# A change to a kernel

A Trainium2 kernel in Tile. Each change is traced through the code before it is run; then its result is given, and at the end why.

## The inputs

From the reference program:

~~~python
D_MODEL = 1024
BATCH = 1
SEQ = 2048
DEPTH = 1
CHUNK = 64
N_META = 16
D_MIX = D_MODEL
HEAD_DIM = 64
LRU_WIDTH = D_MIX // 4
LRU_HEADS = LRU_WIDTH // HEAD_DIM
CONV_A = 4
LRU_C = 8.0
FOX_WIDTH = D_MIX // 2
FOX_HEADS = FOX_WIDTH // HEAD_DIM
Q_BLOCK = 128
RWKV_WIDTH = D_MIX - LRU_WIDTH - FOX_WIDTH
RWKV_HEADS = RWKV_WIDTH // HEAD_DIM
W_RANK = 64
A_RANK = 64
G_RANK = 128
V_RANK = 32
GN_EPS = 64e-5
A_COLS = 2 * LRU_WIDTH
B_COLS = 3 * FOX_WIDTH + FOX_HEADS
C_COLS = 3 * RWKV_WIDTH + W_RANK + A_RANK + G_RANK
D_IN = A_COLS + B_COLS + C_COLS
C_SPLITS = (RWKV_WIDTH, 2 * RWKV_WIDTH, 3 * RWKV_WIDTH, 3 * RWKV_WIDTH + W_RANK, 3 * RWKV_WIDTH + W_RANK + A_RANK)
D_FF = 2816
CONV_F = 3
EPS = 1e-6
kernel_name = "hybrid_lru_fox_rwkv7_stream_block"
~~~

The reference program's inputs, by name, type and shape:

~~~text
x: float32 [1, 2048, 1024]
meta_tokens: float32 [16, 1024]
norm_mix_pre: float32 [1, 1024]
norm_mix_post: float32 [1, 1024]
norm_ffn_pre: float32 [1, 1024]
norm_ffn_post: float32 [1, 1024]
w_in: float32 [1, 1024, 3080]
w_out: float32 [1, 1024, 1024]
lru_conv_w: float32 [1, 4, 256]
lru_conv_b: float32 [1, 256]
lru_gate_a_w: float32 [1, 4, 64, 64]
lru_gate_a_b: float32 [1, 256]
lru_gate_x_w: float32 [1, 4, 64, 64]
lru_gate_x_b: float32 [1, 256]
lru_lambda: float32 [1, 256]
fox_f_bias: float32 [1, 8]
rwkv_mu: float32 [1, 1024]
rwkv_w0: float32 [1, 256]
rwkv_w_up: float32 [1, 64, 256]
rwkv_a0: float32 [1, 256]
rwkv_a_up: float32 [1, 64, 256]
rwkv_g_up: float32 [1, 128, 256]
rwkv_v0: float32 [0, 256]
rwkv_v_down: float32 [0, 256, 32]
rwkv_v_up: float32 [0, 32, 256]
rwkv_k_k: float32 [1, 256]
rwkv_k_a: float32 [1, 256]
rwkv_r_k: float32 [1, 4, 64]
rwkv_ln_w: float32 [1, 256]
rwkv_ln_b: float32 [1, 256]
ffn_up: float32 [1, 1024, 5632]
ffn_conv: float32 [1, 3, 5632]
ffn_down: float32 [1, 2816, 1024]
~~~

## The kernel

This version passes the check below. Parts that the changes do not touch are left out, as marked.

~~~python
from contextlib import ExitStack, nullcontext
import concourse.bass as bass
import concourse.tile as tile
from concourse import mybir
from concourse.masks import make_identity
from concourse._compat import with_exitstack
F32 = mybir.dt.float32
F32R = mybir.dt.float32r
BF16 = mybir.dt.bfloat16
I32 = mybir.dt.int32
AF = mybir.ActivationFunctionType
ALU = mybir.AluOpType
# ... lines 13 to 15 left out
P = 128
D = 1024
KD = D // P
META = 16
SEQ = 2048
# ... lines 21 to 26 left out
NFF = FF // P
class Core:
    def __init__(self, tc, ctx):
# ... lines 30 to 34 left out
        self.const = ctx.enter_context(tc.tile_pool(name="const", bufs=1))
# ... lines 36 to 38 left out
        self.root = self.apart = False
        self.turns = 0
    def n(self, s):
        self.uid += 1
        return f"{s}_{self.uid}"
    def evac(self, out, src):
        self.flip ^= 1
        if self.flip:
            self.acted = self.nc.scalar.activation(out, src, AF.Copy)
        else:
            self.nc.vector.tensor_copy(out, src)
# ... lines 50 to 55 left out
def rsqrt(nc, y, x, t, each=None):
    stt = nc.vector.scalar_tensor_tensor
    nc.vector.tensor_scalar(y.bitcast(I32), x.bitcast(I32), -0.5, RSQRT_SEED, op0=ALU.mult, op1=ALU.add)
    for i in range(3):
        stt(t, y, -0.5, y, op0=ALU.mult, op1=ALU.mult)
        nc.vector.tensor_tensor(t, t, x, op=ALU.mult)
        if each is not None and i == 2:
# ... lines 63 to 66 left out
def rstd_from(nc, v, ss, width, apart=False):
# ... lines 68 to 72 left out
    for _ in range(3):
# ... lines 74 to 80 left out
def rstd_root(core, v, sums, width):
    nc = core.nc
    ms, y = v[:, 0:1], v[:, 2:3]
    nc.vector.tensor_scalar(ms, sums[1], 1.0 / width, EPS, op0=ALU.mult, op1=ALU.add)
    nc.scalar.activation(y, sums[0], AF.Sqrt, scale=1.0 / width, bias=ms)
    nc.vector.reciprocal(y, y)
    return y
def rstd_of(core, v, src, width, junk):
    ss = v[:, 4:5]
    if core.root:
        half = width // 2
        sums = ss, v[:, 5:6]
        for i, acc in enumerate(sums):
            cs = slice(half * i, half * i + half)
            core.nc.scalar.activation(junk[:, cs], src[:, cs], AF.Square, accum_out=acc)
        return rstd_root(core, v, sums, width)
    core.nc.scalar.activation(junk, src, AF.Square, accum_out=ss)
    return rstd_from(core.nc, v, ss, width, core.apart)
def norm_transpose(core, pools, psum, src, rows, gain, pieces, after=nullcontext):
    nc = core.nc
    xt = pools["nt"].tile([P, D], F32, tag="nt_x", name=core.n("xt"))
    nc.sync.dma_start(xt[:rows], src)
    junk = pools["st"].tile([P, D], BF16, tag="stv", name=core.n("xj"))
    v = pools["nt"].tile([P, 6], F32, tag="rs", name=core.n("rs"))
    with after():
        rs = rstd_of(core, v[:rows], xt[:rows], D, junk[:rows])
    nc.vector.scalar_tensor_tensor(xt[:rows], xt[:rows], rs, gain[:rows], op0=ALU.mult, op1=ALU.mult)
    transpose_split(core, psum, xt, rows, pieces)
def transpose_split(core, psum, xt, rows, pieces):
    nc = core.nc
    for k0 in range(0, KD, 4):
        ps = psum.tile([P, 4, P], F32, tag="mm", name=core.n("pst"))
# ... lines 113 to 117 left out
        for hi, lo, c, r0, n in pieces:
            ds_, ss_ = slice(c, c + n), slice(r0, r0 + n)
            nc.scalar.activation(hi[:, ks, ds_], ps[:, :, ss_], AF.Copy)
            nc.vector.tensor_tensor(lo[:, ks, ds_], ps[:, :, ss_], hi[:, ks, ds_], op=ALU.subtract)
def split_load(core, pool, raws, src, shape, tag):
    hi = pool.tile(shape, F32R, tag=tag + "h", name=core.n(tag + "h"))
    lo = pool.tile(shape, F32R, tag=tag + "l", name=core.n(tag + "l"))
    load_parts(core, raws, src, hi[:], lo[:])
    return hi, lo
def load_parts(core, raws, src, hi, lo, behind=()):
    pool, tag, bufs = raws
    raw = pool.tile(list(hi.shape), F32, tag=tag, name=core.n("raw"), bufs=bufs)
    core.loaded = core.nc.sync.dma_start(raw[:], src)
    with ExitStack() as order:
        for ins in behind:
            order.enter_context(core.tc.issue_after(ins.ins))
        core.rounded = core.nc.scalar.activation(hi, raw[:], AF.Copy)
    core.nc.vector.tensor_tensor(lo, raw[:], hi, op=ALU.subtract)
def mm3(nc, out, ah, al, bh, bl, first, last, more=False):
    nc.tensor.matmul(out, ah, bh, start=first, stop=False, skip_group_check=more)
    nc.tensor.matmul(out, ah, bl, start=False, stop=False, skip_group_check=more)
    nc.tensor.matmul(out, al, bh, start=False, stop=last, skip_group_check=more)
def w_in_tokens(part):
    tiles = [(0, META)] + [(META + P * i, P) for i in range(SEQ // P)]
    cuts = ((0, 4, 7), (7, 10, 13), (13, 15, 17))[part]
    return [tiles[a:e] for a, e in zip(cuts, cuts[1:])]
def w_in_norm(core, pools, psum, x, meta, gain, part):
    blocks = []
    for b, tl in enumerate(w_in_tokens(part)):
        t0 = tl[0][0]
        n = sum(r for _, r in tl)
# ... lines 149 to 166 stand in the diff
        pl, tags = (pools["nt"], ("nt_x", "nt_x")) if core.turns % 4 > 1 else (pools["w"], ("wh", "wl"))
        pair = [pl.tile([P, KD, P], F32R, tag=tag, name=core.n(s)) for s, tag in zip(("wh", "wl"), tags)]
    for t, kept in zip(pair, w_in_kept(scr, c0)):
        t = t[:].rearrange("p k c -> p (k c)").bitcast(F32)
        core.loaded = core.nc.sync.dma_start(*((kept, t) if part == 0 else (t, kept)))
    return pair
def w_in_step(core, pools, psum, weights, block, kind, c0, scr):
    nc = core.nc
    wh, wl = weights
    st = pools["st"]
    t0, n, tl, hi, lo = block
    ps = psum.tile([P, 512], F32, tag="mm", name=core.n("psp"))
    for k in range(KD):
        mm3(nc, ps[:, :n], wh[:, k], wl[:, k], hi[:, k], lo[:, k], k == 0, k == KD - 1)
    if kind in ("q", "k"):
        sc = 0.125 if kind == "q" else 1.0
        r0 = c0 - (512 if kind == "q" else 1024)
        oh = st.tile([P, 400], F32R, tag="sth", name=core.n("sth"))
        ol = st.tile([P, 400], F32R, tag="stl", name=core.n("stl"))
        core.acted = nc.scalar.activation(oh[:, :n], ps[:, :n], AF.Copy, scale=sc)
        nc.vector.scalar_tensor_tensor(ol[:, :n], ps[:, :n], sc, oh[:, :n], op0=ALU.mult, op1=ALU.subtract)
        nc.sync.dma_start(scr[kind + "h"][r0 : r0 + P, t0 : t0 + n], oh[:, :n].bitcast(F32))
        nc.sync.dma_start(scr[kind + "l"][r0 : r0 + P, t0 : t0 + n], ol[:, :n].bitcast(F32))
# ... lines 190 to 192 left out
    if kind != "v":
        r0 = c0 if kind == "a" else c0 - 2056 + A_ROWS
        nc.sync.dma_start(scr["p"][r0 : r0 + P, PAD + t0 : PAD + t0 + n], o[:, :n])
        return
    def turn():
        r0 = c0 - 1536
        pt = psum.tile([P, 4, P], F32, tag="mm", name=core.n("psv"))
        for i, (s, rows) in enumerate(tl):
            nc.tensor.transpose(pt[:rows, i], o[:, s - t0 : s - t0 + rows], core.ident[:])
        ot = st.tile([P, 4, P], F32, tag="stv", name=core.n("stv"))
        i0 = 0
        if tl[0][1] < P:
            s, rows = tl[0]
            core.evac(ot[:rows, 0], pt[:rows, 0])
            nc.sync.dma_start(scr["v"][s : s + rows, r0 : r0 + P], ot[:rows, 0])
            i0 = 1
        m = len(tl)
        core.evac(ot[:, i0:m], pt[:, i0:m])
        s = tl[i0][0]
        nc.sync.dma_start(
            scr["v"][s : s + P * (m - i0), r0 : r0 + P].rearrange("(j p) c -> p j c", p=P), ot[:, i0:m]
        )
    return turn
# ... lines 216 to 222 stand in the diff
        nc.sync.dma_start(raw[:], w_in[:, c0 : c0 + 8].rearrange("(k p) c -> p k c", p=P))
        nc.vector.memset(w[:].bitcast(F32), 0.0)
        nc.scalar.activation(w[:, :, 0:8], raw[:], AF.Copy)
        nc.vector.tensor_tensor(w[:, :, 32:40], raw[:], w[:, :, 0:8], op=ALU.subtract)
# ... lines 227 to 233 stand in the diff
            nc.tensor.matmul(ps[:, :n], w[:, k], lo[:, k], start=False, stop=k == KD - 1)
        a = pools["st"].tile([8, 400], F32, tag="sth", name=core.n("fa"))
        nc.scalar.activation(a[:, :n], ps[32:40, :n], AF.Copy)
# ... lines 237 to 246 stand in the diff
    def step(*args):
        after = w_in_step(core, pools, psum, *args, scr)
# ... lines 249 to 254 stand in the diff
            step(w, block, kind, c0)
            yield block is blocks[-1]
    last = [(w_in_weights(core, pools, w_in, c0, scr, part), kind, c0) for kind, c0 in units[-2:]]
    for block in blocks:
        for w, kind, c0 in last:
            step(w, block, kind, c0)
            yield kind == "q" and c0 == last[-1][2]
def scratch(tc, ctx, core):
    dr = ctx.enter_context(tc.tile_pool(name="scr", bufs=1, space=DRAM))
    scr = {
        "p": dr.tile([A_ROWS + C_ROWS, PAD + T], F32, name="scr_p"),
        "v": dr.tile([T, 512], F32, name="scr_v"),
        "f": dr.tile([8, T], F32, name="scr_f"),
        "ch": dr.tile([8, T], F32, name="scr_ch"),
        "cl": dr.tile([8, T], F32, name="scr_cl"),
        "den": dr.tile([8, T], F32, name="scr_den"),
# ... lines 271 to 274 left out
        "part": dr.tile([SEQ, D], F32, name="scr_part"),
        "us": dr.tile([NFF, P, 4 * 512], F32, name="scr_us"),
        "wo": dr.tile([KD, 2, P, D], F32, name="scr_wo"),
# ... lines 278 to 281 left out
        scr[s] = dr.tile([512, T], F32, name="scr_" + s)
# ... lines 283 to 291 left out
    core.future = c.tile([META, META], F32, name="future")
    core.futureb, core.identb = (c.tile([P, P], BF16, name=s) for s in ("futureb", "identb"))
# ... lines 294 to 299 left out
    core.ones_row = c.tile([1, P], F32, name="ones_row")
    nc.vector.memset(core.ones_row[:], 1.0)
    core.ccol = c.tile([P, NKT, NH], F32, name="ccol")
    nc.vector.memset(core.ccol[:], 0.0)
    core.cref = c.tile([P, NKT, NH], F32, name="cref")
    core.ncref = c.tile([1, NKT, NH], F32, name="ncref")
    core.ctail = c.tile([NH, META], F32, name="ctail")
    nc.vector.memset(core.ctail[:], 0.0)
    core.ones_col = c.tile([P, 1], F32R, name="ones_col")
    nc.vector.memset(core.ones_col[:].bitcast(F32), 1.0)
    core.ones_64 = c.tile([META, 64], F32, name="ones_64")
    nc.vector.memset(core.ones_64[:], 1.0)
    core.ones_8 = c.tile([NH, 1], F32, name="ones_8")
    nc.vector.memset(core.ones_8[:], 1.0)
def gate_block(core, R, f_bias, scr, tl):
    nc = core.nc
    t0, n = tl[0][0], sum(r for _, r in tl)
    if t0 == 0:
        core.fb = core.const.tile([NH, 1], F32, name="fb")
# ... lines 319 to 328 left out
    nc.vector.tensor_tensor(x, x, a, op=ALU.subtract)
# ... lines 330 to 339 left out
    nc.scalar.activation(ch, c, AF.Copy, scale=-1.0)
    nc.vector.scalar_tensor_tensor(cl, c, -1.0, ch, op0=ALU.mult, op1=ALU.subtract)
# ... lines 342 to 360 left out
    nc.scalar.activation(core.ncref[:, js].rearrange("p j h -> p (j h)"), ps[0:1, :w], AF.Copy, scale=-1.0)
class Attn:
    ONES = 1
    def __init__(self, core, pool, psum, more, scr):
        self.core, self.pool, self.psum, self.more, self.scr = core, pool, psum, more, scr
# ... lines 366 to 373 left out
        for i in range(self.AHEAD + 1):
            q3 = pool.tile([P, 512], F32R, tag=f"q3_{i}", name=core.n("q3"), bufs=1)
            self.fixed(q3, None, self.ONES)
            self.ring["q3"].append(q3)
            q2 = pool.tile([P, 512], F32R, tag=f"q2_{i}", name=core.n("q2"), bufs=1)
            nc.vector.memset(q2[64:128].bitcast(F32), 0.0)
            self.ring["q2"].append(q2)
# ... lines 381 to 385 left out
            self.ring["k"].append((k1, v1))
    def rear(self, pool, tag):
        k2 = pool.tile([P, 2, KHALF], F32R, tag=tag, name=self.core.n("k2"), bufs=1)
        self.fixed(None, k2, self.ONES)
        self.ring["k2"].append(k2)
    def fixed(self, q, k, ones):
        if q is not None:
# ... lines 393 to 395 left out
        if k is not None:
# ... lines 397 to 409 left out
    def ps(self, tag, bufs):
        return self.psum.tile([P, 512], F32, tag=tag, name=self.core.n(tag), bufs=bufs)
# ... lines 412 to 416 left out
    def keys(self, h, nt):
        nc, scr = self.nc, self.scr
# ... lines 419 to 439 left out
        self.loads.append(values)
        return k1, k2, v1
    def maxima(self, h, b, keys):
        nc, core, scr = self.nc, self.core, self.scr
        k1, k2, v1 = keys
        r = slice(64 * h, 64 * h + 64)
        t0, n, ref = META + 512 * b, 512, 4 * b
# ... lines 447 to 458 left out
        for i, (qo, rows, prior) in enumerate(qt):
# ... lines 460 to 491 left out
    def meta(self, pool):
        nc, core, scr = self.nc, self.core, self.scr
# ... lines 494 to 501 left out
        for t, r0, src in ((k2, 0, "kh"), (q3, 0, "qh"), (k1, 0, "kh"), (k1, 64, "kl"), (q1, 0, "qh"), (q1, 64, "qh"), (q2, 0, "ql")):
            nc.sync.dma_start(t[r0 : r0 + 64].bitcast(F32), heads(src))
        for i, s in enumerate(("ch", "cl")):
# ... lines 505 to 520 left out
        nc.vector.scalar_tensor_tensor(sh[:, 0], sh[:, 0], -1.0, ref, op0=ALU.mult, op1=ALU.subtract)
        tt(sh[:, 1], ref, col, op=ALU.subtract)
# ... lines 523 to 553 left out
    def weights(self, h, b, keys, queries, fill):
        nc, core, scr = self.nc, self.core, self.scr
        k1, k2, v1 = keys
        q1, q2, bias = queries
        t0, n = META + 512 * b, 512
# ... lines 559 to 565 left out
        sums, done = {}, 0
# ... lines 567 to 590 left out
        def group_values(group, ps_, start, end):
            if start:
                sums["po"] = self.psum.tile([P, 512], F32, tag="pv", name=core.n("po"), bufs=1)
# ... lines 594 to 720 left out
        for i, step in enumerate(ready):
# ... lines 722 to 725 left out
        for _ in self.beside:
# ... lines 727 to 729 left out
def columns(core, pool, psum, vecs, name, out=None):
# ... lines 731 to 734 left out
    at = 0
    rows = pool.tile([P, P], F32, tag="colrows", name=core.n("rows"))
# ... lines 737 to 757 left out
CH = 64
# ... lines 759 to 828 left out
class Rwkv:
# ... lines 830 to 835 left out
        self.core, self.pool, self.dpool, self.psum, self.epsum = core, pool, dpool, psum, epsum
        self.scr, self.k = scr, k
# ... lines 838 to 841 left out
    def ps(self):
        return self.psum.tile([P, 512], F32, tag="at", name=self.core.n("rps"), bufs=2)
    def pe(self):
        return self.epsum.tile([P, 512], F32, tag="ae", name=self.core.n("eps"), bufs=1)
    def raw(self, row, c0, c1):
        raw = self.t([P, 2, 260], "raw", bufs=2)[:, :, : c1 - c0]
        self.nc.sync.dma_start(raw, self.scr["p"][row : row + 2 * P, c0:c1].rearrange("(p r) t -> r p t", p=2))
        return raw
    def mixed(self, row, col, c0, n, outs):
        nc, k = self.nc, self.k
        raw = self.raw(C0R + row, c0 - 1, c0 + n)
# ... lines 853 to 857 left out
    def block(self, b):
# ... lines 859 to 861 left out
        c0 = PAD + self.start(b)
        nc, k, core = self.nc, self.k, self.core
# ... lines 864 to 880 left out
        for rows, s, out in ((slice(0, 64), "w0_h", sig), (slice(64, 128), "a0_h", av)):
# ... lines 882 to 891 left out
        rows = min(P, n)
# ... lines 893 to 946 left out
    def chunks(self, b, nch, sg, rav, bk, wc, bon):
        nc, k, core = self.nc, self.k, self.core
# ... lines 949 to 954 left out
        for c0 in range(0, m2, 4):
# ... lines 956 to 1102 left out
        gt, rp = self.t([P, m2, CH], "gt"), rav[:, :, 0]
# ... lines 1104 to 1119 left out
        gain = self.ps().rearrange("p (c a t) -> p c a t", a=2, t=64)
# ... lines 1121 to 1144 left out
        on = og[:R_, 0:4].rearrange("p j t -> p (j t)")[:, : 256 * ntl].rearrange("p (q a t) -> p q a t", a=2, t=P)
        fo = og[:, 8:12].rearrange("p j t -> p (j t)")[:, : 2 * CH * nch].rearrange("p (a t) -> p a t", a=2)
        sm = self.t([P, 4, ntl * 2, 2], "gsm")
        mean, ss, r1, t0 = (sm[:R_, i] for i in range(4))
# ... lines 1149 to 1198 left out
        t0 = self.start(b) + a
# ... lines 1200 to 1243 left out
def lru_block(core, R, scr, k, b):
    nc = core.nc
    t0 = max(0, Rwkv.start(b))
    n = min(T, Rwkv.start(b + 1)) - t0
    c0 = PAD + t0
    tt = nc.vector.tensor_tensor
    stt = nc.vector.scalar_tensor_tensor
    def tl(s):
        return R.t([P, 256], s, bufs=2 if s == "lu" else 1)[:, :n]
    def raw(row, a):
# ... lines 1254 to 1295 left out
        self.core, self.pools, self.wide, self.turn = core, pools, False, -1
# ... lines 1297 to 1304 left out
def w_out_split(core, pool, w_out, scr):
    for k in range(KD):
        raw = pool.tile([P, D], F32, tag="nt_x", name=core.n("raw"))
# ... lines 1308 to 1310 left out
        hi, lo = (pool.tile([P, D], F32R, tag="nt_x", name=core.n("wo")) for _ in range(2))
# ... lines 1312 to 1318 left out
def w_out_load(core, pool, scr):
    nc = core.nc
    wh = pool.tile([P, KD, D], F32R, tag="woh", name="woh", bufs=1)
    wl = pool.tile([P, KD, D], F32R, tag="wol", name="wol", bufs=1)
# ... lines 1323 to 1326 left out
def w_out_tile(core, pool, psum, scr, w, x, meta, gain, s, rows, v, after=(), behind=()):
    nc = core.nc
    wh, wl = w
# ... lines 1330 to 1333 left out
        for ins in after:
# ... lines 1335 to 1364 left out
        core.finished = nc.vector.tensor_tensor(x[:rows, cs], x[:rows, cs], y, op=ALU.add)
def add_scaled(core, pool, halves, gain, x, junk):
    nc = core.nc
    v = pool.tile([P, 8], F32, tag="rs2", name=core.n("rs2"))
    sums = v[:, 4:5], v[:, 5:6]
# ... lines 1370 to 1382 left out
HK = KD // 2
SUPERS = 3
# ... lines 1385 to 1390 left out
    xt = pool.tile([P, D], F32, tag="nt_x", name=core.n("xt"))
    t0 = s + META - HALO
    core.nc.sync.dma_start(xt[:rows], scr["h"][t0 : t0 + rows, :])
    return xt
def ffn_norm(core, psum, xt, s, rows, rs, gain, quarters, sup, after=nullcontext):
# ... lines 1396 to 1417 left out
def ffn_sums(core, q, after=nullcontext):
# ... lines 1419 to 1424 left out
def split(core, hi, lo, src, eng=None):
    core.nc.scalar.activation(hi, src, AF.Copy)
    (eng or core.nc.vector).tensor_tensor(lo, src, hi, op=ALU.subtract)
def ffn_operand(core, pools, q, i):
    core.slot = (getattr(core, "slot", -1) + 1) % len(pools)
# ... lines 1430 to 1433 left out
def up_sums(core, pool, w_up, scr, js):
    nc = core.nc
    tt = nc.gpsimd.tensor_tensor
    n = HK // 2
    for j, z in ((j, n * i) for j in js for i in range(2)):
        t = pool.tile([P, 4, n, P], F32, tag="us", name=core.n("us"))
        for i in range(4):
            r0, c0 = P * (HK * (i % 2) + z), FF * (i // 2) + P * j
            nc.sync.dma_start(t[:, i], w_up[r0 : r0 + n * P, c0 : c0 + P].rearrange("(k p) c -> p k c", p=P))
        g0, g1, v0, v1 = (t[:, i] for i in range(4))
        tt(v1, v0, v1, op=ALU.add)
        for o, x, y in ((v0, g0, v0), (g0, v1, g0), (g1, g1, g0)):
            tt(o, x, y, op=ALU.subtract)
        out = scr["us"][j].rearrange("p (s k c) -> p s k c", s=4, c=P)
        nc.sync.dma_start(out[:, :, z : z + n], t[:])
        yield
# ... lines 1450 to 1464 left out
class UpWeights:
    def __init__(self, core, raws, ring, w_up, scr, j, sup):
        self.core, self.raws, self.ring, self.w_up, self.scr, self.j = core, raws, ring, w_up, scr, j
        self.own = sup == 0 and j not in EARLY
        self.raw = {s: self.load(s) for s in ("g0", "v0", "v1", "g1")} if self.own else {}
    def new(self):
        return self.raws.tile([P, HK, P], F32, tag="uq", name=self.core.n("uq"))
    def load(self, s):
        raw, j = self.new(), self.j
        if s in SUMS:
            src = self.kept(s)
        else:
            r0, c0 = 512 * int(s[1]), FF * (s[0] == "v") + P * j
            src = self.w_up[r0 : r0 + 512, c0 : c0 + P].rearrange("(k p) c -> p k c", p=P)
# ... lines 1479 to 1483 left out
    def operand(self, i):
        core, s = self.core, OPERANDS[i][0]
        if not self.own:
            raw = self.load(s)
        elif s in SUMS:
            x, y, op = SUM_OF[s]
            raw = self.raw[s] = self.raw["v0"] if s == "s3" else self.new()
            core.nc.gpsimd.tensor_tensor(raw[:], self.raw[x][:], self.raw[y][:], op=op)
            core.nc.sync.dma_start(self.kept(s), raw[:])
        else:
            raw = self.raw[s]
# ... lines 1495 to 1498 left out
EARLY = range(1, NFF, 2)
# ... lines 1500 to 1511 left out
def ffn_up(core, raws, ring, pool, banks, w_up, cw, scr, between, tokens):
# ... lines 1513 to 1515 left out
    units = [(sup, j) for sup in range(SUPERS) for j in range(NFF)]
# ... lines 1517 to 1522 left out
    def conv(src, u, j, n):
        y = pool.tile([P, FBLK], F32, tag="uy", name=core.n("uy"), bufs=UY)
        cc = u * NFF + j
        core.taken = nc.scalar.activation(y[:, :n], src[:, 2 : n + 2], AF.Copy, scale=cw[:, 88 + cc : 89 + cc])
        for i in (1, 0):
            core.conved = stt(
                y[:, :n], src[:, i : n + i], cw[:, 44 * i + cc : 44 * i + cc + 1], y[:, :n], op0=ALU.mult, op1=ALU.add
# ... lines 1530 to 1534 left out
        core.pooled = nc.gpsimd.tensor_tensor(v[:, :n], g[:, :n], v[:, :n], op=ALU.mult)
        nc.sync.dma_start(scr["ff"][P * j : P * j + P, b0 : b0 + n], v[:, :n])
    for at, (sup, j) in enumerate(units):
# ... lines 1538 to 1541 left out
        more = at + 1 < len(units)
        if more:
            ahead = UpWeights(core, raws, ring, w_up, scr, *units[at + 1][::-1])
        ws_next, bank = [], {}
        turn ^= 1
        for i, (name, (_, _, at_)) in enumerate(PRODUCTS.items()):
# ... lines 1548 to 1554 left out
            behind = nullcontext()
            if name in ("p1", "p5", "p6"):
                t = s({"p1": "ga", "p5": "vb", "p6": "u2"}[name])
                copied = nc.scalar.activation(t, ps, AF.Copy)
                ga, vb, u2 = (t, None, None) if name == "p1" else (ga, t, None) if name == "p5" else (ga, vb, t)
                if at == 0:
                    behind = core.tc.issue_after(copied.ins)
            with behind:
                if at == 0 and len(ws) < 7:
                    ws.append(own.operand(len(ws)))
                if at == 0 and len(xs) < 7:
                    xs.append(tokens(0, len(xs)))
                if j == NFF - 1 and more:
                    xs[i] = tokens(sup + 1, i)
                if more:
                    ws_next.append(ahead.operand(i))
            if name in ("p1", "p5", "p6"):
                pass
            elif name == "p3":
# ... lines 1574 to 1576 left out
            elif name == "p7":
                tt(vb, ps, vb, op=ALU.add)
                vb = conv(vb, 1, j, n[1])
            elif name == "p2":
# ... lines 1581 to 1584 left out
            else:
                src = ps
                if not more:
                    src = s("ga")
                    nc.scalar.activation(src, ps, AF.Copy)
                va = conv(src, 1, j, n[0])
# ... lines 1591 to 1601 left out
def down_operands(core, raw, slot, w_down, scr, k, some=range(len(DOWN_PRODUCTS))):
    out, of = [], list(DOWN_PRODUCTS.values())
    for i in some:
        s, t = of[i][1], raw()
        if s in DOWN_SUMS:
            a = 512 * DOWN_SUMS.index(s)
            src = scr["ds"][k, :, a : a + 512]
        else:
            r0, c0 = P * (2 * k + int(s[1])), 512 * (s[0] == "r")
            src = w_down[r0 : r0 + P, c0 : c0 + 512]
        core.nc.sync.dma_start(t, src)
        hl = slot()
        split(core, hl[:, 0], hl[:, 1], t, core.nc.gpsimd if i in DOWN_POOLED else None)
        out.append(hl)
    return out
class Down:
    def __init__(self, core, spool, fpool, rpool, epool, psum, scr, gain, out):
        self.core, self.spool, self.fpool, self.rpool, self.epool, self.psum = core, spool, fpool, rpool, epool, psum
        self.scr, self.gain, self.out = scr, gain, out
    def side(self, k, pair):
        core, nc = self.core, self.core.nc
        u = self.fpool.tile([P, 8, P], F32, tag="u", name=core.n("u"))
        src = self.scr["ff"][2 * P * k : 2 * P * (k + 1), 2 * P * pair : 2 * P * (pair + 1)]
        self.loaded = nc.sync.dma_start(
            u[:, 0:4].rearrange("p (j i) t -> p j (i t)", j=2), src.rearrange("(j p) t -> p j t", p=P)
        )
        if k == DOWN_PAIRS:
            fo = self.fpool.tile([P, 2, 4, P], F32R, tag="fo", name=core.n("fo"))
            split(core, fo[:, 0], fo[:, 1], u[:, 0:4])
            return {s: (fo[:, 0, i], fo[:, 1, i]) for i, s in enumerate(("b0", "a0", "b1", "a1"))}
# ... lines 1632 to 1634 left out
        tt(s2, s1, a0, op=ALU.subtract)
        tt(s3, a0, b0, op=ALU.subtract)
        tt(s4, a1, s2, op=ALU.subtract)
        fo = self.fpool.tile([P, 2, 7, P], F32R, tag="fo", name=core.n("fo"))
        split(core, fo[:, 0], fo[:, 1], u[:, 1:8])
        return {s: (fo[:, 0, i], fo[:, 1, i]) for i, s in enumerate(DOWN_SIDE)}
    def bank(self):
        return self.psum.tile([P, 512], F32, tag="dn", name=self.core.n("psd"))
    def pair(self, pair, ks, weights, ahead, rest=None, stored=False, following=None):
        core, nc = self.core, self.core.nc
# ... lines 1645 to 1648 left out
        def products(k, side, some):
            for (name, (s, _)), wk in list(zip(DOWN_PRODUCTS.items(), weights(k)))[some]:
                last = k == ks[-1] and not (rest and name in ("p2", "p3", "p4"))
                mm3(nc, ps[name][:], *side[s], wk[:, 0], wk[:, 1], k == ks[0], last, stored)
        kept = []
        for i, k in enumerate(ks):
            side = self.side(k, pair)
            weights(k)
            ahead(i)
            products(k, side, slice(0, 4))
            kept.append((k, side, slice(4, None)))
            while kept and not (rest and following is None and k == ks[-2]):
                products(*kept.pop(0))
            if stored and i == DOWN_STORED:
                for name, half in zip(("p4", "rb", "p2", "p3"), self.parts):
                    if name == "rb":
                        nc.scalar.activation(ps[name][:], half[:], AF.Copy)
                    else:
                        tt(ps[name][:], ps[name][:], half[:], op=ALU.add)
            if following is not None and k == ks[-DOWN_FETCH]:
                with core.tc.issue_after(self.loaded.ins):
                    self.parts = self.fetch(following)
        if rest:
            side = self.side(DOWN_PAIRS, pair)
            for name, s, c in (("p4", "b", 0), ("rb", "b", 512), ("p2", "a", 0), ("p3", "a", 512)):
                for i in range(2):
                    wh, wl = (rest[i][:, j, c : c + 512] for j in range(2))
                    mm3(nc, ps[name][:], *side[f"{s}{i}"], wh, wl, not stored and name == "rb" and i == 0, i == 1, stored)
# ... lines 1677 to 1680 left out
        nc.scalar.activation(la, ps["p1"][:], AF.Copy)
        nc.scalar.activation(rb, ps["p5"][:], AF.Copy)
        nc.scalar.activation(lb, ps["p7"][:], AF.Copy)
# ... lines 1684 to 1692 left out
    def fetch(self, pair):
        out = []
        for i, c in ((0, 0), (0, 512), (1, 0), (1, 512)):
            t0 = P * (2 * pair + i)
            t = self.rpool.tile([P, 512], F32, tag="dq", name=self.core.n("pt"))
            self.core.nc.sync.dma_start(t[:], self.scr["part"][t0 : t0 + P, c : c + 512])
            out.append(t)
        return out
    def rows(self, pair):
        out = []
        for i in range(2):
            t0 = META + P * (2 * pair + i)
            t = self.spool.tile([P, D], F32, tag="hx", name=self.core.n("hx"))
            self.core.nc.sync.dma_start(t[:], self.scr["h"][t0 : t0 + P, :])
            out.append(t)
        return out
    def first(self, pair, ks, weights, ahead):
        nc = self.core.nc
        for i, halves in zip((1, 0), self.pair(pair, ks, weights, ahead)):
            t0 = P * (2 * pair + i)
            for c, y in enumerate(halves):
                nc.sync.dma_start(self.scr["part"][t0 : t0 + P, 512 * c : 512 * c + 512], y)
    def second(self, pair, ks, weights, ahead, rest, stored, following):
        core, nc = self.core, self.core.nc
        a, b, junk = self.pair(pair, ks, weights, ahead, rest, stored, following)
        with core.tc.issue_after(self.loaded.ins):
            hx = self.rows(pair)
        for i, halves in ((0, b), (1, a)):
            t0 = P * (2 * pair + i)
            for c, done in enumerate(add_scaled(core, self.spool, halves, self.gain, hx[i], junk)):
                if following is None:
                    nc.sync.dma_start(self.out[t0 : t0 + P, 512 * c : 512 * c + 512], done)
            if following is not None:
                nc.sync.dma_start(self.out[t0 : t0 + P, :], hx[i][:])
READY = 13
# ... lines 1728 to 1732 left out
class Beside:
    def __init__(self, pace):
        self.pace, self.due, self.gens = pace, 0.0, []
    def add(self, gen):
        self.gens.append(gen)
    def step(self):
        while self.gens:
            try:
                next(self.gens[0])
                return True
            except StopIteration:
                self.gens.pop(0)
        return False
    def advance(self):
        self.due += self.pace if self.gens else 0.0
        while self.due >= 1.0:
            self.due -= 1.0
            if not self.step():
                break
    def finish(self):
        while self.step():
            pass
def recurrences(core, R, lk, f_bias, scr, blocks, part):
    for blk in blocks:
        gate_block(core, R, f_bias, scr, blk[2])
        yield
    for b in ((0, 1, 2), (3, 4, 5), (6, 7, 8))[part]:
        gen = R.block(b)
        while next(gen) != R.SOLVED:
            yield
        yield from R.ending
        R.ending = gen
        yield from lru_block(core, R, scr, lk, b)
_INS = [
    "x", "meta_tokens", "norm_mix_pre", "norm_mix_post", "norm_ffn_pre", "norm_ffn_post", "w_in", "w_out",
    "lru_conv_w", "lru_conv_b", "lru_gate_a_w", "lru_gate_a_b", "lru_gate_x_w", "lru_gate_x_b", "lru_lambda",
    "fox_f_bias", "rwkv_mu", "rwkv_w0", "rwkv_w_up", "rwkv_a0", "rwkv_a_up", "rwkv_g_up", "rwkv_k_k", "rwkv_k_a",
    "rwkv_r_k", "rwkv_ln_w", "rwkv_ln_b", "ffn_up", "ffn_conv", "ffn_down",
# ... lines 1771 to 1773 left out
def hybrid_block_kernel(ctx: ExitStack, tc: tile.TileContext, args, out):
    a = {s: v[0] if s != "meta_tokens" else v for s, v in args.items()}
    nc = tc.nc
    core = Core(tc, ctx)
    scr = scratch(tc, ctx, core)
    x, meta = a["x"], a["meta_tokens"]
    out = out[0]
    base = core.const
    def run(gen):
        for _ in gen:
            pass
    def pool(es, name, bufs, **kw):
        return es.enter_context(tc.tile_pool(name=name, bufs=bufs, **kw))
    right = {"side": "right"}
    early = {"reuse_waits": "tile"}
    def spread(pl, vec, name):
        t = pl.tile([P, D], F32, tag=name, name=name)
        nc.sync.dma_start(t[:], vec.rearrange("(o n) -> o n", o=1).broadcast_to([P, D]))
        return t
    rsv = base.tile([P, 6 * len(FFN_TILES)], F32, name="rsv")
    cw = base.tile([P, 3 * 2 * NFF], F32, name="ffn_cols")
    with ExitStack() as p1:
        core.const = pool(p1, "const1", 1)
        dp = pool(p1, "dp", 2, space=DRAM)
        rec = ExitStack()
        ps_rw = pool(rec, "ps_rw", 2, space=PSUM, **right)
        ps_ae = pool(rec, "ps_ae", 1, space=PSUM, **right)
        rc = pool(rec, "rc", 1, **right)
        gp = pool(rec, "gp", 1, **right)
        rp = pool(rec, "rp", 1, **right)
        with ExitStack() as p1a:
# ... lines 1805 to 1812 stand in the diff
                if part == 0:
                    zeros = pools["st"].tile([P, PAD], F32, tag="sth", name="zeros")
                    nc.vector.memset(zeros[:], 0.0)
# ... lines 1816 to 1827 stand in the diff
                            s[5:]: (v.rearrange("h d -> (h d)") if s == "rwkv_r_k" else v)
                            for s, v in a.items() if s.startswith("rwkv_")
                        },
                    )
                    lk = lru_consts(
                        core, gp, ps_ae,
                        {
                            "conv_w": a["lru_conv_w"], "conv_b": a["lru_conv_b"], "ga_w": a["lru_gate_a_w"],
                            "ga_b": a["lru_gate_a_b"], "gx_w": a["lru_gate_x_w"], "gx_b": a["lru_gate_x_b"],
                            "lam": a["lru_lambda"],
                        },
# ... lines 1839 to 1844 stand in the diff
                for whole in units:
                    if whole and i == READY + 1:
                        beside.add(recurrences(core, R, lk, a["fox_f_bias"], scr, blocks, part))
                    beside.advance()
                    if not whole:
                        continue
                    if part == 1 and i > 1:
                        next(split_out, None)
                    if part and i % 2 == 0:
                        with tc.issue_after(core.loaded.ins):
                            next(sums, None)
                    i += 1
                run(sums) if part == 2 else None
                if part < 2:
                    following = w_in_norm(core, pools, ps_mm, x, meta, g_pre, part + 1)
        beside.finish()
        for _ in R.ending:
            pass
        rec.close()
        p2 = ExitStack()
        ps_wo = [pool(p2, "ps_wo", 2, space=PSUM, **right)]
        with ExitStack() as p1b:
# ... lines 1867 to 1873 left out
    with ExitStack() as p3:
# ... lines 1875 to 1881 left out
        tiles = [
            [(i, f, r) for i, (f, r) in enumerate(FFN_TILES) if f < FBLK * 2 * s + FBLK + FN and f + r > FBLK * 2 * s]
# ... lines 1884 to 1886 left out
        with p2:
            ps_wo.append(pool(p2, "ps_wo2", 1, space=PSUM, **right))
# ... lines 1889 to 1895 left out
            for i, (f, rows) in enumerate(FFN_TILES):
                with tc.issue_after(at.steps[-2].ins) if i in HELD else nullcontext():
                    rs[i] = w_out_tile(
                        core, wp, banks, scr, w, x, meta, g_post, f + META - HALO, rows,
# ... lines 1900 to 1903 left out
                banks.wide = core.root = i >= LATE - 1
                core.apart = not core.root
                if i == LATE:
                    with tc.issue_after(core.finished.ins):
                        at.later.pop()[2]()
                for _ in range(NORMS if i > LATE else 0):
                    if todo:
                        q, f, rows = todo.pop(0)
# ... lines 1912 to 1915 left out
        ps_f.append(pool(p3, "ps_f1", 3, space=PSUM, **early))
# ... lines 1917 to 1919 left out
        sums, ws, down, fetched = [iter(())], {}, [], []
        def fetch():
            if todo:
                q, f, rows = todo.pop(0)
                fetched.append((q, f, rows, ffn_fetch(core, np_, scr, f, rows)))
        def slot():
            down.append(down.pop(0))
            home = down[-1]
            return home.tile([P, 2, 512], F32R, tag="dw", name=core.n("dw")) if hasattr(home, "tile") else home
        def between(sup, j):
            for _ in range(1 + (j % 4 == 3) if sup else 0):
# ... lines 1931 to 1936 left out
            elif j == 1:
                kept = qp.tile([P, DOWN_KEPT, 2, 512], F32R, tag="q", name=core.n("qd"))
                down.extend(kept[:, i] for i in range(DOWN_KEPT))
                down.append(gf.tile([P, 2, 512], F32R, tag="g_fpre", name=core.n("kd"))[:])
            elif sup == SUPERS:
                if j in DOWN_FROM:
                    raw = lambda: tmp.tile([P, 512], F32, tag="uq", name=core.n("raw"))[:]
                    k = DOWN_FROM.index(j)
                    some = range(min(len(DOWN_PRODUCTS), len(down) - len(DOWN_PRODUCTS) * k))
                    ws[k] = down_operands(core, raw, slot, a["ffn_down"], scr, k, some)
            elif fetched:
                q, f, rows, xt = fetched.pop(0)
                fetch()
                behind = lambda: tc.issue_after(core.conved.ins)
                if rs[q] is None:
# ... lines 1952 to 1954 left out
                    for half, acc in enumerate(sums_):
                        with tc.issue_after(core.taken.ins):
# ... lines 1957 to 1962 left out
                if not fetched:
                    sums.append(ffn_sums(core, quarters[sup], lambda: tc.issue_after(core.pooled.ins)))
            else:
                for _ in range(2):
                    next(sums[-1], None)
        later = down_sums(core, tmp, a["ffn_down"], scr, lambda: tc.issue_after(core.pooled.ins))
        ffn_up(
            core, tmp, uw, up, ps_f, a["ffn_up"], cw, scr, between,
            lambda sup, i: ffn_operand(core, xo, quarters[sup], i),
        )
    with ExitStack() as p4:
# ... lines 1974 to 1977 left out
        g_fpost = dpe.tile([P, D], F32, tag="gain", name="g_fpost")
        dpo = pool(p4, "dpo", 2, **early)
        dws = [pool(p4, f"dw{i}", n, **early) for i, n in enumerate(DOWN_SLOTS[:2])]
        dpe = [dpe] * 2 + [pool(p4, "dpe1", 1, **early)] * 3
        dwn = pool(p4, "dwn", 1, **early)
        dws += [pool(p4, f"dw{i + 2}", n, **early) for i, n in enumerate(DOWN_SLOTS[2:])]
        down[:0] = [dws[i] for i, n in DOWN_TURNS for _ in range(n)]
        steps = Down(core, dpo, dpf, dwr, dpe, ps_d, scr, g_fpost, out)
        pairs = SEQ // (2 * P)
        ended = core.taken.ins, core.conved.ins
        def weights(k):
            have = ws.setdefault(k, [])
            if len(have) < len(DOWN_PRODUCTS):
                raw = lambda: dwr.tile([P, 512], F32, tag="dq", name=core.n("raw"))[:]
                with ExitStack() as behind:
                    for ins in ended if k in range(*DOWN_HELD) else ():
                        behind.enter_context(tc.issue_after(ins))
                    some = range(len(have), len(DOWN_PRODUCTS))
                    have += down_operands(core, raw, slot, a["ffn_down"], scr, k, some)
            return have
        rest = []
        for i in range(2):
            rest.append(dwn.tile([P, 2, D], F32R, tag=f"r{i}", name=core.n("dwn")))
        for pair in range(pairs - 1):
            def ahead(i):
                if pair == DOWN_REST and i == DOWN_AHEAD:
                    for i, t in enumerate(rest):
                        at = P * (2 * DOWN_PAIRS + i)
                        with tc.issue_after(steps.loaded.ins):
                            load_parts(core, (dpo, "hx", None), a["ffn_down"][at : at + P, :], t[:, 0], t[:, 1])
            steps.first(pair, range(DOWN_CUT), weights, ahead)
            if pair == 1:
                gain = a["norm_ffn_post"].rearrange("(o n) -> o n", o=1).broadcast_to([P, D])
                nc.sync.dma_start(g_fpost[:], gain)
        def ahead(i):
            k = DOWN_CUT + i - DOWN_AHEAD
            if k in range(DOWN_CUT, DOWN_PAIRS):
                with tc.issue_after(steps.loaded.ins):
                    weights(k)
        steps.second(pairs - 1, range(DOWN_PAIRS), weights, ahead, rest, False, 0)
        for pair in range(pairs - 1):
            following = pair + 1 if pair < pairs - 2 else None
            steps.second(pair, range(DOWN_CUT, DOWN_PAIRS), weights, lambda i: None, rest, True, following)
def kernel(**inputs):
# ... lines 2022 to 2024 left out
    from concourse import mybir as _mybir
    from concourse.bass_utils import run_bass_kernel_spmd as _run
    nc = _bacc.Bacc("TRN2", target_bir_lowering=False, num_devices=1, dynamic_dma_scratch_size=2048)
    arrays, args = {}, {}
    for name in _INS:
        a = _np.ascontiguousarray(inputs[name])
        arrays[f"in_{name}_dram"] = a
        args[name] = nc.dram_tensor(
            f"in_{name}_dram", a.shape, _mybir.dt.from_np(a.dtype), kind="ExternalInput"
        ).ap()
    shape, dtype = _OUTS[0]
    out = nc.dram_tensor("out_0_dram", shape, _mybir.dt.from_np(_np.dtype(dtype)), kind="ExternalOutput").ap()
# ... lines 2037 to 2040 left out
~~~

## The check

Each version is built for the chip and then run in the instruction-level simulator with its race detector on. The run must end, and the outputs must be finite and agree with the reference within bounds. A version can fail by a data race, a semaphore race, a deadlock, NaN or inf, wrong values, a read of memory that it has not written, or a refusal by the build. The simulator fills memory that was never written with NaN and refuses most reads of bytes that still belong to an earlier tile. Tile gives a tile its slot at its first write; tiles of one tag take their slots in the order in which the code first writes them, while other ready work may be reordered; a deadlock over slots is found when the kernel is built.

## Change 1, to the kernel above

~~~diff
--- before.py
+++ after.py
@@ -149,18 +149,31 @@
         hi = pools["xn"].tile([P, KD, n], F32R, tag=f"xh{b}", name=core.n("xh"))
         lo = pools["xn"].tile([P, KD, n], F32R, tag=f"xl{b}", name=core.n("xl"))
         blocks.append((t0, n, tl, hi, lo))
-    for t0, n, tl, hi, lo in blocks:
-        for s, rows in tl:
-            src = meta if s < META else x[s - META : s - META + rows, :]
-            late = part == 1 and (s, rows) not in blocks[0][2][:2]
-            after = (lambda: core.tc.issue_after(core.rounded.ins)) if late else nullcontext
-            norm_transpose(core, pools, psum, src, rows, gain, [(hi, lo, s - t0, 0, rows)], after)
+    def tile(block, s, rows):
+        t0, _, _, hi, lo = block
+        src = meta if s < META else x[s - META : s - META + rows, :]
+        late = part == 1 and (s, rows) not in blocks[0][2][:2]
+        after = (lambda: core.tc.issue_after(core.rounded.ins)) if late else nullcontext
+        norm_transpose(core, pools, psum, src, rows, gain, [(hi, lo, s - t0, 0, rows)], after)
+    core.unturned = []
+    for block in blocks:
+        for s, rows in block[2]:
+            if part == 0 and block is blocks[1]:
+                core.unturned.append((block, s, rows))
+            else:
+                tile(block, s, rows)
+    core.turn_tile = lambda: tile(*core.unturned.pop(0))
     return blocks
 def w_in_kept(scr, c0):
     return scr["wk"][c0 // P]
-def w_in_weights(core, pools, w_in, c0, scr, part):
-    if part == 0:
-        src = w_in[:, c0 : c0 + P].rearrange("(k p) c -> p k c", p=P)
+def w_in_weights(core, pools, w_in, c0, scr, part, raw=None):
+    src = w_in[:, c0 : c0 + P].rearrange("(k p) c -> p k c", p=P)
+    if raw is not None:
+        pair = hi, lo = [pools["w"].tile([P, KD, P], F32R, tag=s, name=core.n(s)) for s in ("wh", "wl")]
+        core.loaded = core.nc.sync.dma_start(raw, src)
+        core.rounded = core.nc.scalar.activation(hi[:], raw, AF.Copy)
+        core.nc.vector.tensor_tensor(lo[:], raw, hi[:], op=ALU.subtract)
+    elif part == 0:
         pair = split_load(core, pools["w"], (pools["nt"], "nt_x", None), src, [P, KD, P], "w")
     else:
         core.turns += part == 2
@@ -216,7 +229,8 @@
 def w_in_gate(core, pools, psum, w_in, blocks, scr, part):
     nc = core.nc
     c0 = 2048
-    w = pools["w"].tile([P, KD, P], F32R, tag="wh", name=core.n("fw"))
+    home, tag = ("w", "wh") if part else ("us", "us")
+    w = pools[home].tile([P, KD, P], F32R, tag=tag, name=core.n("fw"))
     flat, kept = w[:].rearrange("p k c -> p (k c)").bitcast(F32), w_in_kept(scr, 3 * D)[0]
     if part == 0:
         raw = pools["st"].tile([P, KD, 8], F32, tag="stv", name=core.n("fraw"))
@@ -227,7 +241,7 @@
         nc.sync.dma_start(kept, flat)
     else:
         nc.sync.dma_start(flat, kept)
-    for t0, n, tl, hi, lo in blocks:
+    def products(t0, n, tl, hi, lo):
         ps = psum.tile([P, 512], F32, tag="mm", name=core.n("psf"))
         for k in range(KD):
             nc.tensor.matmul(ps[:, :n], w[:, k], hi[:, k], start=k == 0, stop=False)
@@ -237,10 +251,9 @@
         o = pools["st"].tile([8, 400], F32, tag="stl", name=core.n("fo"))
         nc.vector.tensor_tensor(o[:, :n], ps[0:8, :n], a[:, :n], op=ALU.add)
         nc.sync.dma_start(scr["f"][:, t0 : t0 + n], o[:, :n])
-    yield False
-    yield True
+    return products
 def w_in_part(core, pools, psum, w_in, blocks, scr, part):
-    yield from w_in_gate(core, pools, psum, w_in, blocks, scr, part)
+    gate = w_in_gate(core, pools, psum, w_in, blocks, scr, part)
     units = [("c", 2056 + P * i) for i in range(8)] + [("a", P * i) for i in range(4)]
     units += [(s, c + P * i) for s, c in (("k", 1024), ("v", 1536), ("q", 512)) for i in range(4)]
     waiting = [None]
@@ -249,6 +262,28 @@
         if waiting[0]:
             waiting[0]()
         waiting[0] = after
+    if part == 0:
+        raws = pools["rp"].tile([P, 2, KD, P], F32, tag="rw_e", name=core.n("raw"))
+        firsts = [
+            (w_in_weights(core, pools, w_in, c0, scr, part, raws[:, i]), kind, c0)
+            for i, (kind, c0) in enumerate(units[:2])
+        ]
+        for i, block in enumerate(blocks):
+            gate(*block)
+            yield i > 0
+            for w, kind, c0 in firsts:
+                step(w, block, kind, c0)
+                if i == 0:
+                    core.turn_tile()
+                yield i > 0
+            while core.unturned:
+                core.turn_tile()
+        del units[:2]
+    else:
+        for block in blocks:
+            gate(*block)
+        yield False
+        yield True
     for kind, c0 in units[:-2]:
         w = w_in_weights(core, pools, w_in, c0, scr, part)
         for block in blocks:
@@ -1805,8 +1840,10 @@
             ps_mm = pool(p1a, "ps_mm", 5, space=PSUM)
             g_pre = spread(pool(p1a, "gpre", 1), a["norm_mix_pre"], "g_pre")
             pools = {"xn": pool(p1a, "xn", 1), "nt": pool(p1a, "nt", 4), "w": pool(p1a, "w", 2), "st": pool(p1a, "st", 2)}
-            sums = up_sums(core, pool(p1a, "us", 1), a["ffn_up"], scr, EARLY)
+            pools["us"], pools["rp"] = pool(p1a, "us", 1), rp
+            sums = up_sums(core, pools["us"], a["ffn_up"], scr, EARLY)
             split_out = w_out_split(core, pools["nt"], a["w_out"], scr)
+            core.root = True
             following = w_in_norm(core, pools, ps_mm, x, meta, g_pre, 0)
             for part in range(3):
                 blocks = following
@@ -1816,12 +1853,17 @@
                     for r in range(0, A_ROWS + C_ROWS, P):
                         nc.gpsimd.dma_start(scr["p"][r : r + P, 0:PAD], zeros[:])
                 units = w_in_part(core, pools, ps_mm, a["w_in"], blocks, scr, part)
-                for _ in range(READY if part == 0 else 0):
+                for i in range(READY if part == 0 else 0):
                     while not next(units):
                         pass
+                    core.root = core.root and not i
+                    if i == 4:
+                        begun = core.loaded.ins
                 if part == 0:
                     attn_consts(core)
                     shared, core.const = core.const, rc
+                    p1c = ExitStack()
+                    p1c.enter_context(tc.issue_after(begun))
                     rk = rwkv_consts(
                         core, gp, ps_ae,
                         {
@@ -1839,6 +1881,7 @@
                     )
                     core.const = shared
                     columns(core, gp, ps_ae, [a["ffn_conv"].rearrange("i (r p) -> (i r) p", p=P)], "", cw)
+                    p1c.close()
                     R = Rwkv(core, rp, dp, ps_rw, ps_ae, scr, rk)
                     beside = Beside(PACE)
                 i = READY + 1 if part == 0 else 1
~~~

### Trace

1. The hunks, in order.
- `w_in_norm`: the loop body becomes a local `tile`. In part 0 the tiles of `blocks[1]` go to `core.unturned`, and `core.turn_tile` pops them.
- `w_in_weights`: a new `raw` branch loads into a caller's buffer. It uses pool `w` (tags `wh`, `wl`) and sets `core.loaded` and `core.rounded`.
- `w_in_gate`: the part 0 weight moves from `w`/`wh` to `us`/`us`. The generator becomes a function that returns `products`.
- `w_in_part`: part 0 keeps two weight pairs, with raws in pool `rp`, tag `rw_e`, and interleaves gate, steps and tile turning.
- Kernel body: `pools["us"]` and `pools["rp"]` are added, `core.root = True` is set early and cleared in the READY loop, and `begun` with `p1c` orders the constant loads.

2. Block contents in part 0. `cuts` is (0, 4, 7). Block 0 holds rows 16 + 3·128 = 400, and block 1 holds tiles 4, 5, 6, so n = 384. `core.unturned` gets 3 entries `(block, s, rows)`, which match `tile(block, s, rows)`. The five-way unpack `t0, _, _, hi, lo = block` matches `(t0, n, tl, hi, lo)`. The local name `tile` hides the module only inside this function, where the other uses are attributes such as `pools["xn"].tile`. In parts 1 and 2 every tile takes the `else`, as before.

3. Does any matmul read block 1's `hi`/`lo` before they are written? Trips for i = 0: `gate(*block)` on block 0, yield False; step of `firsts[0]`, `core.turn_tile()` (tile 4), yield False; step of `firsts[1]`, tile 5, yield False; then `while core.unturned:` turns tile 6. For i = 1, `gate(*blocks[1])` is traced after all three writes, which cover columns 0 to 383 of the 384. The pops number exactly three, so `pop(0)` never meets an empty list: for i = 1 `turn_tile` is guarded by `if i == 0` or by the while. Closed.

4. Yield count. Before: gate gave one True, then each unit of `units[:-2]` gave one True. Now i = 0 gives only False and i = 1 gives three True values, for gate and two units. `del units[:2]` removes exactly those two, leaving 18 of 20, and `units[-2:]` is unchanged. After 13 whole values the generator stands at the same unit as before, so `READY + 1` keeps its meaning. In parts 1 and 2 the `else` runs the gate on both blocks and yields False, True, as the old gate did.

5. The `wh`/`wl` slots, with `bufs=2`. The two `firsts` pairs take both slots of each tag. Would the gate weight need a third `wh` while both are held? In part 0 it now sits in `us`: `home, tag = ("w", "wh") if part else ("us", "us")`. The third pair (unit 2) is first written after the last step of `firsts` is traced; for its slots its writers wait on earlier work, the matmuls of `firsts` among it. Those matmuls need block 1's tiles, which take `nt_x` slots. At that time `nt_x` is wanted only by earlier norm tiles, because the first two raws moved to `rp`; unit 2's raw is later in order. No cycle forms.

6. The `us` slot. The gate weight is [128, 8, 128] at 4 bytes, 4096 bytes per partition. The `up_sums` tile is [P, 4, 2, P], also 4096 bytes. With `bufs=1`, can the two overlap in time? `next(sums, None)` runs only under `if part and i % 2 == 0`, so after part 0's last `gate` call. The sums tile waits for the release of the gate weight, whose readers (the `ALU.subtract`, the matmuls and `nc.sync.dma_start(kept, flat)`) are all traced earlier. The gate of parts 1 and 2 uses `wh`, so the tag is never wanted in the reverse order. The memset covers the whole tile before the store, and the pool is made before the units exist. Closed.

7. The `rw_e` tile is [P, 2, 8, P] F32, 8192 bytes. Each half is written by `dma_start(raw, src)` and read by the activation and the subtraction on the same half, so no unwritten byte is read. `rp` is open, being entered on `rec` before `p1a`. R's later tile of that tag, if there is one, waits on the release of these readers, which do not depend on R. Whether the pool grows depends on the size of R's own `rw_e`, in left-out lines, so no total can be formed. The operands are legal: ACT writes F32R `hi` from an SBUF source, and VectorE subtracts two SBUF tiles starting at partition 0, one start quadrant as the Trainium skill's VectorE page asks.

8. The pair after the raw branch: `pair = hi, lo = [...]` binds `pair` to a list of two, so `zip(pair, w_in_kept(scr, c0))` stores both. The slots are 2056 // 128 = 16 and 2184 // 128 = 17. They lie apart from the gate's 24. Parts 1 and 2 read back slots that were written.

9. `core.root`. While True, `rstd_of` uses `v[:, 4:5]` and `v[:, 5:6]`; the tile is `[P, 6]`, so both columns exist. Each half of 512 columns gets its own Square sum. `rstd_root` forms `ms = sums1/1024 + EPS`, then sqrt(sums0/1024 + ms), then the reciprocal: the right value, with every column written before it is read. The PSUM of `transpose_split` is untouched. All seven part 0 tiles are turned before the first True yield. `core.root and not i` keeps True at i = 0 and clears it at i = 1, so part 1 uses `rstd_from` again. Is Sqrt accurate enough? The Trainium skill's ScalarE page measures at most 58 ULP over [1,2), near 7e-6 relative, and the shrunk norm path already uses the same function for later tiles. The bound of the check is not printed, but an error of this size is common to a whole row and small against exp's.

10. `begun`. At i = 4 the generator has yielded at the end of unit 3; `core.loaded` is that unit's store of `lo` on the sync queue. The block adds edges from later-traced sync instructions to this earlier one. Could the store wait on the constants? It needs a `wh`/`wl` slot freed by steps of earlier units, which use `xn`, `st` and `ps_mm` tiles and `core.ident`, none of which `rwkv_consts`, `lru_consts` or `columns` writes. `p1c.close()` comes before `R` is made, so no recurrence load inherits the edge. No cycle.

11. Shared small tags. `stv` (2 slots) sees junk of block 0, the gate `raw`, then junk of tiles 4 to 6; `raw` is read by instructions traced at once, the junk by none, and none is held over another. `mm` (5 slots) holds `psf`, `psp` and `pst` singly. `scr["f"]` for both blocks is written before `gate_block` is traced in `recurrences`. For part 1's `late` tiles, `core.rounded` is evaluated when called and was last set by `load_parts` of a part 0 unit, an earlier ACT instruction. Nothing opens.

12. Weighing. No trip reads before a write, the counts match, and both slot reuses run forward in trace order. The riskiest new access is block 1's gate and step matmuls on `xh1`/`xl1`, closed by `while core.unturned:` before i = 1. What remains is the unprinted size and slot count of R's `rw_e`, which could end in a refusal for space. The forecast is that the version passes.

Verdict before the run: it passes the check (chance of passing: 85 in 100).

### Result

The version passed the check. It also gave the right result on a Trainium2 chip.

## Why change 1 passed

A near version deadlocked:

~~~text
DeadlockException: Deadlock detected!
Tile rwix_297_2266 (needed by I-2267, InstTensorCopy from kernel.py::1036) is waiting for a slot of tag 'rw_ix' of pool 'rp' (bufs=1); all of that tag's slots are held by rwix_218_1757.
Tile rwxf_477_3648 (needed by I-3649, InstMemset from kernel.py::1065) is waiting for a slot of tag 'rw_xf' of pool 'rp' (bufs=1); all of that tag's slots are held by rwxf_304_2350.
Tile wh_29_257 (needed by I-260, InstActivation from kernel.py::175) is waiting for a slot of tag 'wh' of pool 'w' (bufs=2); all of that tag's slots are held by fw_25_243, wh_27_250.
[cut]
~~~

From that version to this one:

~~~diff
--- before.py
+++ after.py
@@ -167,9 +167,8 @@
 def w_in_kept(scr, c0):
     return scr["wk"][c0 // P]
-def w_in_weights(core, pools, w_in, c0, scr, part, inside=False):
+def w_in_weights(core, pools, w_in, c0, scr, part, raw=None):
     src = w_in[:, c0 : c0 + P].rearrange("(k p) c -> p k c", p=P)
-    if inside:
+    if raw is not None:
         pair = hi, lo = [pools["w"].tile([P, KD, P], F32R, tag=s, name=core.n(s)) for s in ("wh", "wl")]
-        raw = lo[:].bitcast(F32)
         core.loaded = core.nc.sync.dma_start(raw, src)
         core.rounded = core.nc.scalar.activation(hi[:], raw, AF.Copy)
@@ -231,5 +230,6 @@
     nc = core.nc
     c0 = 2048
-    w = pools["w"].tile([P, KD, P], F32R, tag="wh", name=core.n("fw"))
+    home, tag = ("w", "wh") if part else ("us", "us")
+    w = pools[home].tile([P, KD, P], F32R, tag=tag, name=core.n("fw"))
     flat, kept = w[:].rearrange("p k c -> p (k c)").bitcast(F32), w_in_kept(scr, 3 * D)[0]
     if part == 0:
@@ -264,5 +264,9 @@
         waiting[0] = after
     if part == 0:
-        firsts = [(w_in_weights(core, pools, w_in, c0, scr, part, True), kind, c0) for kind, c0 in units[:2]]
+        raws = pools["rp"].tile([P, 2, KD, P], F32, tag="rw_e", name=core.n("raw"))
+        firsts = [
+            (w_in_weights(core, pools, w_in, c0, scr, part, raws[:, i]), kind, c0)
+            for i, (kind, c0) in enumerate(units[:2])
+        ]
         for i, block in enumerate(blocks):
             gate(*block)
@@ -1837,5 +1841,6 @@
             g_pre = spread(pool(p1a, "gpre", 1), a["norm_mix_pre"], "g_pre")
             pools = {"xn": pool(p1a, "xn", 1), "nt": pool(p1a, "nt", 4), "w": pool(p1a, "w", 2), "st": pool(p1a, "st", 2)}
-            sums = up_sums(core, pool(p1a, "us", 1), a["ffn_up"], scr, EARLY)
+            pools["us"], pools["rp"] = pool(p1a, "us", 1), rp
+            sums = up_sums(core, pools["us"], a["ffn_up"], scr, EARLY)
             split_out = w_out_split(core, pools["nt"], a["w_out"], scr)
             core.root = True
~~~

The new order in part 0 keeps three weights alive together. `gate(*block)` and both pairs in `firsts` are used on block 0 and again on block 1, so none can be released in between. Pool `w` has `bufs=2`. The two `wh` tiles of `firsts` fill tag `wh`, so the gate weight must live elsewhere: `home, tag = ("w", "wh") if part else ("us", "us")`, with `pools["us"]` now shared with `up_sums`.

The near version kept the gate weight in `wh`. Its message names the result: `wh_29_257` waits while `fw_25_243` and `wh_27_250` hold both slots. The first slot frees after the gate matmuls of block 1. Their `mm` tile is first written after that of the block 0 step that needs `wh_29`, and a tag's tiles take their slots in that order, so the slot cannot come free. The `rw_ix` and `rw_xf` waits in the same message are likely downstream.

The single `us` slot does not move the cycle. The gate weight is 8·128·4 = 4096 bytes per partition, as is a sums tile of 4·2·128·4. `sums` is first advanced when `part` is nonzero, after block 1's gate in part 0. In parts 1 and 2 the code issues the gate's matmuls on every block before it comes to any unit weight, so `wh` suffices there. The deciding rule, that a tag's slots stay held until the last use of their tiles, comes from the code and the message.

The trace in hindsight. Step 5 decided it: it asked whether the gate weight would need a third `wh` and closed it with the `home, tag` line; step 6 closed the reverse risk on `us`. Step 4 is false in "leaving 18 of 20": `units` has 8 + 4 + 12 = 24 entries, so 22 remain after `del units[:2]`. Its 13 whole values still end at the same unit. Step 6 names `next(sums, None)` but leaves out `run(sums) if part == 2`, which also advances it, later still. The result settles step 7's open space question about `rw_e`, which rested on left-out lines, and step 9's open question on the accuracy of the Sqrt form, for the check's inputs.

To carry over. When a change interleaves weights over several blocks, count the tiles of each tag that stay in use until the last block, compare with `bufs`, and check that any borrowed slot's other user starts only after the last use.
